# A change to a kernel

A Trainium2 kernel in Tile. Each change is traced through the code before it is run; then its result is given, and at the end why.

## The inputs

From the reference program:

~~~python
D_MODEL = 1024
BATCH = 1
SEQ = 512
DEPTH = 2
GRID_W = 64
NORM_EPS = 1e-6
NA_HEADS = 8
NA_HEAD_DIM = 64
NA_WIDTH = NA_HEADS * NA_HEAD_DIM
NA_KH_MAX = 8
NA_KW = 16
SSD_D_INNER = D_MODEL
SSD_HEAD_DIM = 64
SSD_HEADS = SSD_D_INNER // SSD_HEAD_DIM
SSD_GROUPS = 4
SSD_STATE = 128
SSD_CONV = 4
SSD_CHUNK = 128
SSD_CONV_DIM = SSD_D_INNER + 2 * SSD_GROUPS * SSD_STATE
DT_MIN = 0.001
DT_MAX = 0.1
EVEN_SPLITS = [NA_WIDTH, 2 * NA_WIDTH, 3 * NA_WIDTH,
               3 * NA_WIDTH + SSD_D_INNER,
               3 * NA_WIDTH + SSD_D_INNER + SSD_CONV_DIM]
EVEN_IN_WIDTH = 3 * NA_WIDTH + SSD_D_INNER + SSD_CONV_DIM + 2 * SSD_HEADS
EVEN_MIX_WIDTH = NA_WIDTH + SSD_D_INNER
GQA_HEADS = 16
GQA_KV_HEADS = 4
GQA_HEAD_DIM = 64
GQA_Q_WIDTH = GQA_HEADS * GQA_HEAD_DIM
GQA_KV_WIDTH = GQA_KV_HEADS * GQA_HEAD_DIM
ODD_IN_WIDTH = GQA_Q_WIDTH + 2 * GQA_KV_WIDTH
ROPE_THETA = 10000.0
Q_BLOCK = 128
FFN_HIDDEN = -(-8 * D_MODEL // (3 * 256)) * 256
N_ODD = DEPTH // 2
~~~

The reference program's inputs, by name, type and shape:

~~~text
x: float32 [1, 512, 1024]
even_mix_norm: float32 [1, 1024]
even_w_in: float32 [1, 1024, 4640]
na_q_norm: float32 [1, 64]
na_k_norm: float32 [1, 64]
na_rel_bias: float32 [1, 8, 15, 31]
ssd_conv_w: float32 [1, 4, 2048]
ssd_conv_b: float32 [1, 2048]
ssd_dt_bias: float32 [1, 2, 16]
ssd_A_log: float32 [1, 2, 16]
ssd_D: float32 [1, 16]
ssd_out_norm: float32 [1, 1024]
even_w_out: float32 [1, 1536, 1024]
odd_mix_norm: float32 [1, 1024]
odd_w_qkv: float32 [1, 1024, 1536]
gqa_q_norm: float32 [1, 64]
gqa_k_norm: float32 [1, 64]
odd_w_out: float32 [1, 1024, 1024]
ffn_norm: float32 [2, 1024]
ffn_w13: float32 [2, 1024, 5632]
ffn_w2: float32 [2, 2816, 1024]
~~~

## The kernel

This version passes the check below. Parts that the changes do not touch are left out, as marked.

~~~python
from contextlib import ExitStack
import numpy as np
import concourse.bass as bass
import concourse.tile as tile
from concourse import mybir
from concourse._compat import with_exitstack
F32 = mybir.dt.float32
F32R = mybir.dt.float32r
AF = mybir.ActivationFunctionType
ALU = mybir.AluOpType
AX = mybir.AxisListType
PSUM = bass.MemoryType.PSUM
DRAM = bass.MemoryType.DRAM
P = 128
S = 512
D = 1024
KB = D // P
EPS = 1e-6
GRID_W = 64
ROWS = S // GRID_W
NA_H = 8
NA_KW = 16
HD = 64
SSD_H = 16
SSD_G = 4
RG = SSD_H // SSD_G
NCH = 4
FFN_HIDDEN = 2816
HB = FFN_HIDDEN // P
GQ_H = 16
GQ_KV = 4
NEG = -1.0e30
NA_WIN = ((0, 1), (1, 2), (2, 3), (0, 3))
W2_SPLIT = (8, 8, 6)
NSLOT = 12
NA_QUOTA = (12, 12, 10, 10, 8, 8, 6, 6, 6, 6)
DT_STEP = 96
LEAD = (12, 12, 12, 0)
SSD_QUOTA = ((10, 8, 10, 2, 12), (10, 8, 10, 2, 12), (10, 8, 10, 2, 12), (10, 8, 10, 2, 12))
NORM_LAG = (12, 12, 6, 14)
SCRATCH = 2048
SHIFT = 136
PB, HLB = 6, 4
WARM = 10
WR, WH, WL = 2, 3, 3
LNEXP = "natural_log_exp_and_others"
_VEC = [("g_even", 8), ("g_ffn0", 8), ("g_odd", 8), ("g_ffn1", 8), ("conv_w", 64), ("conv_b", 16),
        ("out_norm", 8), ("dskip", 8), ("na_q", 1), ("na_k", 1), ("gq_q", 2), ("gq_k", 2),
        ("a_log", 32), ("dt_b", 32)]
VOFF = {}
_o = 0
for _n, _w in _VEC:
    VOFF[_n] = _o
    _o += _w
NVEC = _o
_CST = [("ident", 128), ("ones", 128), ("le", 128), ("ge", 128), ("bo64", 128), ("bo32", 128), ("sel", 2)]
COFF = {}
_o = 0
for _n, _w in _CST:
    COFF[_n] = _o
    _o += _w
NCST = _o
@with_exitstack
def encoder_kernel(ctx: ExitStack, tc: tile.TileContext, xt, vec, cst, rope, nab, w_v, w_qk, w_dt, w_ssd,
                   w_o0, w_t0, w_fa, w_fb, w_kv, w_gv, w_gq, w_o1, out):
    nc = tc.nc
    V, A, G, T = nc.vector, nc.scalar, nc.gpsimd, nc.tensor
    kp = ctx.enter_context(tc.tile_pool(name="kp", bufs=1))
    xpool = ctx.enter_context(tc.tile_pool(name="xpool", bufs=KB))
    sp = ctx.enter_context(tc.tile_pool(name="sp", bufs=NSLOT))
    xgpool = ctx.enter_context(tc.tile_pool(name="xgpool", bufs=2 * KB))
    wsp = ctx.enter_context(tc.tile_pool(name="wsp", bufs=1))
    sm = ctx.enter_context(tc.tile_pool(name="sm", bufs=3))
    dp = ctx.enter_context(tc.tile_pool(name="dp", bufs=1, space=DRAM))
    pp = ctx.enter_context(tc.tile_pool(name="pp", bufs=1, space=PSUM))
    V.memset(sm.tile([P, SHIFT], F32, name="shift", tag="shift", bufs=1)[:, 0:1], 0.0)
    BANKS = {"p": 2, "x": 1, "s": 2, "t": 2, "c": 1}
    turns = {"p": ["p", "p", "x"]}
    def bank(name, tag="p"):
        if tag in turns:
            turns[tag].append(turns[tag].pop(0))
            tag = turns[tag][-1]
        return pp.tile([P, S], F32, name=name, tag=f"p{tag}", bufs=BANKS[tag])
    def slot(name, dt=F32):
        return sp.tile([P, S], dt, name=name, tag="s")
    def xslot(name, dt=F32):
        return xpool.tile([P, S], dt, name=name, tag="x")
    def xgslot(name):
        return xgpool.tile([P, S], F32R, name=name, tag="xg")
    def laner(pool):
        def lane(name, tag, bufs, dt=F32, cols=S):
            return pool.tile([P, cols], dt, name=name, tag=tag, bufs=bufs)
        return lane
    def small(name, cols, bufs=3, parts=P, dt=F32):
        return sm.tile([parts, cols], dt, name=name, tag=f"sm_{name}", bufs=bufs)
    def f(ap):
        return ap.bitcast(F32)
    cstt = kp.tile([P, NCST], F32, name="cstt")
    vect = kp.tile([P, NVEC], F32, name="vect")
    epst = kp.tile([P, 1], F32, name="epst")
    V.memset(epst, EPS)
    def cs(n, w=None):
        o = COFF[n]
        return cstt[:, o:o + (w or dict(_CST)[n])]
    def vc(n, i=0, w=1):
        o = VOFF[n] + i
        return vect[:, o:o + w]
    ident, ones = cs("ident"), cs("ones")
    ones_r = kp.tile([P, P], F32R, name="ones_r")
    def sum_rows(ps, sq, name, eng=V):
        hi, lo = slot(f"{name}_qh", F32R), slot(f"{name}_ql", F32R)
        A.activation(hi, sq, AF.Copy)
        eng.tensor_tensor(lo, sq, f(hi), ALU.subtract)
        T.matmul(ps, ones_r, lo, start=True, stop=False)
        T.matmul(ps, ones_r, hi, start=False, stop=True)
    def load_w(src, cols, name, eng=None):
        hi = wsp.tile([P, 1024], F32R, name=f"{name}_h", tag="wh", bufs=WH)
        lo = wsp.tile([P, 1024], F32R, name=f"{name}_l", tag="wl", bufs=WL)
        raw = wsp.tile([P, 1024], F32, name=f"{name}_r", tag="wr", bufs=WR)[:, 0:cols]
        parts = src if isinstance(src, list) else [src]
        for n, part in enumerate(parts):
            w = cols // len(parts)
            nc.sync.dma_start(raw[:, n * w:(n + 1) * w], part)
        A.activation(hi[:, 0:cols], raw, AF.Copy)
        (eng or V).tensor_tensor(lo[:, 0:cols], raw, f(hi)[:, 0:cols], ALU.subtract)
        return hi, lo
    def mm3(ps, w, wc, x, xc, first, last, wn=P):
        (wh, wl), (xh, xl) = w, x
        a, b = slice(wc, wc + wn), xc
        T.matmul(ps, wl[:, a], xh[:, b], start=first, stop=False)
        T.matmul(ps, wh[:, a], xl[:, b], start=False, stop=False)
        T.matmul(ps, wh[:, a], xh[:, b], start=False, stop=last)
    ALL = slice(0, S)
    def stream(blocks, ahead):
        ws = []
        for n, (_, matmuls) in enumerate(blocks):
            while len(ws) < min(len(blocks), n + 1 + ahead):
                ws.append(blocks[len(ws)][0]())
            yield from matmuls(ws[n])
    def project(ps, src, xg, name, eng=None):
        w = load_w(src, 1024, name, eng)
        for k in range(KB):
            mm3(ps, w, k * P, xg[k], ALL, k == 0, k == KB - 1)
    def prep(xt, g, name, mk=xgslot):
        hi, lo = mk(f"{name}_xh"), mk(f"{name}_xl")
        A.activation(hi, xt, AF.Copy, scale=g)
        V.scalar_tensor_tensor(lo, xt, g, f(hi), ALU.mult, ALU.subtract)
        return hi, lo
    def accsq(acc, xt, name, eng=V):
        if acc is None:
            acc = slot(f"{name}_acc")
            A.activation(acc, xt, AF.Square)
            return acc
        sq = slot(f"{name}_sq")
        A.activation(sq, xt, AF.Square)
        eng.tensor_tensor(acc, acc, sq, ALU.add)
        return acc
    def rsqrt_wide(ps, inv, name):
        m = slot(f"{name}_m")
        A.activation(m, ps, AF.Identity, scale=inv, bias=epst)
        return rsqrt_tile(m, name)
    def rsqrt_tile(m, name):
        r = slot(f"{name}_r")
        t = slot(f"{name}_t")
        A.activation(r, m, AF.Ln)
        A.activation(r, r, AF.Exp, scale=-0.5)
        A.activation(t, r, AF.Square)
        V.tensor_tensor(t, t, m, ALU.mult)
        V.tensor_scalar(t, t, -0.5, 1.5, ALU.mult, ALU.add)
        V.tensor_tensor(r, r, t, ALU.mult)
        return r
    def rsqrt_small(m, r, t):
        A.activation(r, m, AF.Ln)
        A.activation(r, r, AF.Exp, scale=-0.5)
        V.tensor_tensor(t, r, r, ALU.mult)
        V.tensor_tensor(t, t, m, ALU.mult)
        V.tensor_scalar(t, t, -0.5, 1.5, ALU.mult, ALU.add)
        V.tensor_tensor(r, r, t, ALU.mult)
    def bcast_rstd(acc, name):
        ps = bank(f"{name}_ss", "c")
        sum_rows(ps, acc, name)
        return rsqrt_wide(ps, 1.0 / D, name)
    res = [None] * KB
    def even_mixer(lp):
        lane = laner(lp)
        def mixslot(name):
            return lane(name, "mix", 20, F32R)
# ... lines 188 to 191 left out
        for _ in range(WARM):
            T.matmul(warm[:, 0:P], zt, zt, start=True, stop=True)
        nc.sync.dma_start(vect, vec)
        xe, vws = [], []
        early = []
        for n in range(2):
            t = lp.tile([P, 6, S], F32R, name=f"early{n}", tag="grp", bufs=3)
            early += [t[:, i] for i in range(6)]
        early += [mixslot(f"early{n}") for n in range(12, 16)]
        for k in range(KB):
            res[k] = xslot(f"x{k}")
            nc.sync.dma_start(res[k], xt[k])
            c, kk = k // 2, k % 2
            if kk == 0:
                vws.append(wsp.tile([P, 1024], F32, name=f"wv{c}_r", tag="wr", bufs=WR))
            nc.sync.dma_start(vws[c][:, kk * S:(kk + 1) * S], w_v[c, :, kk * S:(kk + 1) * S])
        nc.sync.dma_start(cstt, cst)
        A.activation(ones_r, ones, AF.Copy)
        vps = [bank(f"vps{t}", "st"[t // 2]) for t in range(4)]
        wrap = [[slot(f"wrap{i}_{j}", F32R) for j in range(2)] for i in range(2)]
        acc = None
        for k in range(KB):
            c, kk = k // 2, k % 2
            xe.append(prep(res[k], vc("g_even", k), f"e{k}", lambda name: early.pop(0)))
            if kk == 0:
                wh = wsp.tile([P, 1024], F32R, name=f"wv{c}_h", tag="wh", bufs=WH)
                wl = wsp.tile([P, 1024], F32R, name=f"wv{c}_l", tag="wl", bufs=WL)
            ws_ = slice(kk * S, (kk + 1) * S)
            A.activation(wh[:, ws_], vws[c][:, ws_], AF.Copy)
            V.tensor_tensor(wl[:, ws_], vws[c][:, ws_], f(wh)[:, ws_], ALU.subtract)
            for i in range(2):
                wt, w0_ = wrap[i][k // 4], (k % 4) * P
# ... lines 224 to 226 left out
            for t in (1, 2, 3, 0):
                if t:
                    parts.append((t, *(x_[:, t * P - 64:t * P + 64] for x_ in xe[k])))
                else:
                    parts.append((t, *(w_[k // 4][:, (k % 4) * P:(k % 4 + 1) * P] for w_ in wrap)))
            for n in range(3):
                for t, xh, xl in parts:
                    x_, w_ = ((xh, wh), (xl, wh), (xh, wl))[n]
                    T.matmul(vps[t], x_, w_[:, ws_], start=k + n == 0, stop=k == KB - 1 and n == 2)
        for k in range(KB):
            acc = accsq(acc, res[k], "e")
        pst = bank("rstdt", "c")
        for t in range(1, 4):
            T.matmul(pst[:, t:t + 1], acc[:, t * P - 64:t * P + 64], ones[:, 0:1], start=True, stop=True)
        T.matmul(pst[0:64, 0:1], acc[:, 448:512], ones[:, 0:1], start=True, stop=True)
        T.matmul(pst[64:128, 0:1], acc[:, 0:64], ones[:, 0:1], start=True, stop=True)
        rt, rtm, rtt = small("rt", 8, 1), small("rtm", 4, 1), small("rtt", 4, 1)
        V.tensor_scalar(rtm, pst[:, 0:4], 1.0 / D, EPS, ALU.mult, ALU.add)
        rsqrt_small(rtm, rt[:, 0:4], rtt)
        V.tensor_copy(rt[0:64, 4:8], rt[64:128, 0:4])
        V.tensor_copy(rt[64:128, 4:7], rt[0:64, 1:4])
        V.tensor_copy(rt[64:128, 7:8], rt[0:64, 0:1])
        rstd = bcast_rstd(acc, "rp")
        vt = []
        for t in range(4):
            v = slot(f"vt{t}")
            A.activation(v, vps[t], AF.Copy, scale=rt[:, t:t + 1])
            vt.append(v)
        rs2 = small("rs2", 4, 1)
        V.tensor_tensor(rs2, rt[:, 4:8], rt[:, 4:8], ALU.mult)
        def v3(t):
            return t.rearrange("p (a h) -> p a h", a=4)
        def pi(t):
            return t.rearrange("p (r g c) -> p g r c", r=8, g=8, c=8)
        def cols(t):
            return t.rearrange("p (g r c) -> p g r c", r=8, g=8, c=8)
        xn = []
        def normalise(k):
            t = slot(f"n{k}")
            V.tensor_tensor(pi(t), cols(res[k]), cols(rstd), ALU.mult)
            xn.append(prep(t, vc("g_even", k), f"n{k}"))
        HALF = slice(0, 64), slice(64, 128)
        def qk_matmuls(w, name):
            qk_bank.append(bank(name))
            for k in range(KB):
                mm3(qk_bank[-1], w, k * P, xe[k], ALL, k == 0, k == KB - 1)
                yield
        def q_block(w, b):
            yield from qk_matmuls(w, f"qps{b}")
            normalise(2 * b)
            normalise(2 * b + 1)
# ... lines 278 to 319 left out
        def qk_blocks(b):
            yield lambda: load_w(w_qk[b], 1024, f"wq{b}"), lambda w: q_block(w, b)
            yield lambda: load_w(w_qk[4 + b], 1024, f"wk{b}"), lambda w: k_block(w, b)
# ... lines 323 to 384 left out
        W = NCH * 32
# ... lines 386 to 388 left out
        cumd = dp.tile([2, 16, S], F32, name="cumd")
        ecumd = dp.tile([2, 16, S], F32, name="ecumd")
        def d3v(t):
            return t.rearrange("p (c h) -> p c h", c=NCH)
        def dt_path():
            dps = bank("dps")
            raw = wsp.tile([P, 1024], F32, name="wdt_r", tag="wr", bufs=WR)[:, 0:S]
            wdt = wsp.tile([P, 1024], F32R, name="wdt_h", tag="wh", bufs=WH)[:, 0:KB * 96]
# ... lines 397 to 455 left out
        def conv(ps, cb, o):
            A.activation(o, ps, AF.Identity, scale=vc("conv_w", cb * 4 + 2), bias=vc("conv_b", cb))
            for j in (0, 1, 3):
                a, b = max(0, 2 - j), min(S, S + 2 - j)
                V.scalar_tensor_tensor(o[:, a:b], ps[:, a + j - 2:b + j - 2], vc("conv_w", cb * 4 + j), o[:, a:b],
                                       ALU.mult, ALU.add)
        def ssd_blocks(g):
            gt = lp.tile([P, 6, S], F32, name=f"grp{g}", tag="grp", bufs=3)
            conv_cols = (8 + g, 12 + g, 2 * g, 2 * g + 1)
            def matmuls(w, i):
                ps = bank(f"g{g}_{i}")
                for k in range(KB):
                    mm3(ps, w, k * P, xn[k], ALL, k == 0, k == KB - 1)
                    yield
                if i > 3:
                    A.activation(gt[:, i], ps, AF.Copy)
                else:
                    conv(ps, conv_cols[i], gt[:, i])
                if i == 3:
                    si = A.activation(gt, gt, AF.Silu)
                    with tc.issue_after(si.ins):
                        with tc.high_priority():
                            A.preload_act_table_set(LNEXP)
                    ready[g] = gt
# ... lines 480 to 482 left out
        def c4(t):
            return t.rearrange("p (c l) -> p c l", c=NCH)
        def ssd_group(g, gt):
# ... lines 486 to 516 left out
            H = lane(f"H{g}", "hs", 1, cols=3 * S).rearrange("p (n d h e) -> p n d h e", n=3, d=2, h=RG)
# ... lines 518 to 535 left out
            for i in range(2):
                yd = bank(f"yd{g}_{i}", "c")
                es = []
                for hh in range(2):
# ... lines 540 to 546 left out
                    def per_chunk(t):
                        return t[:, :, 16 + h:17 + h].to_broadcast([P, NCH, P])
# ... lines 549 to 551 left out
                    if em:
                        G.tensor_tensor(c4(cbk), c4(cbk), per_chunk(d3v(cum)), ALU.subtract)
                    for c in range(NCH):
                        cc = slice(c * P, (c + 1) * P)
                        jf, jb = c * 32 + h, c * 32 + 16 + h
                        A.activation(m[:, cc], cbl[:, cc], AF.Copy, scale=dt[:, jf:jf + 1])
                        if not mm:
                            V.scalar_tensor_tensor(m[:, cc], cbg[:, cc], dt[:, jb:jb + 1], m[:, cc],
                                                   ALU.mult, ALU.add)
                        A.activation(e[:, cc], cf[:, cc], AF.Identity, bias=ncum[:, jf:jf + 1])
                        if not em:
                            V.scalar_tensor_tensor(e[:, cc], cbk[:, cc], cum[:, jb:jb + 1], e[:, cc],
                                                   ALU.subtract, ALU.min)
                    if mm:
                        V.tensor_tensor(m, m, mb, ALU.add)
                    if em:
                        V.tensor_tensor(e, e, cbk, ALU.min)
                    A.activation(e, e, AF.Exp)
                    V.tensor_tensor(e, e, m, ALU.mult)
                    es.append(e)
                yield 2 + 2 * i
                for c in range(NCH):
                    for hh, e in enumerate(es):
                        T.matmul(yd[64 * hh:64 * hh + 64, c * P:(c + 1) * P],
                                 xtok[i][:, c * P + hh * 64:c * P + hh * 64 + 64], e[:, c * P:(c + 1) * P],
                                 start=True, stop=True)
                y = slot(f"y{g}_{i}")
                V.scalar_tensor_tensor(yd, xT[i], vc("dskip", 2 * g + i), yd, ALU.mult, ALU.add)
                for d in range(2):
                    yo = bank(f"yo{g}_{i}_{d}", "t")
                    ec = lane(f"ec{g}_{i}_{d}", "nb", 2)
                    for hh in range(2):
                        h = g * RG + 2 * i + hh
                        nc.sync.dma_start(ec[64 * hh:64 * hh + 64, :], ecumd[d, h:h + 1, :].to_broadcast([64, S]))
                    for n in range(3):
                        c = n + 1 if d == 0 else 2 - n
                        T.matmul(yo[:, c * P:(c + 1) * P], H[:, n, d, 2 * i:2 * i + 2], cT[:, c * P:(c + 1) * P],
                                 start=True, stop=True)
                    rng = slice(P, S) if d == 0 else slice(0, 3 * P)
                    V.tensor_tensor(ec[:, rng], yo[:, rng], ec[:, rng], ALU.mult)
                    V.tensor_tensor(yd[:, rng], yd[:, rng], ec[:, rng], ALU.add)
                V.tensor_tensor(y, yd, zs[i], ALU.mult)
                ys.append(y)
                if i == 0:
                    yield 3
            ssd_y[g] = ys
        ssd_y = {}
        def ssd_norm(g):
            ys = ssd_y[g]
            sqs = [slot(f"gsq{g}_{i}") for i in range(2)]
            for i in range(2):
                A.activation(sqs[i], ys[i], AF.Square)
            V.tensor_tensor(sqs[0], sqs[0], sqs[1], ALU.add)
            hi, lo = slot(f"gs{g}_qh", F32R), slot(f"gs{g}_ql", F32R)
            A.activation(hi, sqs[0], AF.Copy)
            V.tensor_tensor(lo, sqs[0], f(hi), ALU.subtract)
            yield
            gs = bank(f"gs{g}", "s")
            T.matmul(gs, ones_r, lo, start=True, stop=False)
            T.matmul(gs, ones_r, hi, start=False, stop=True)
            r = rsqrt_wide(gs, 1.0 / 256, f"gn{g}")
            for i in range(2):
                yn = slot(f"yn{g}_{i}")
                V.tensor_tensor(cols(yn), pi(ys[i]), pi(r), ALU.mult)
                ssd_out[2 * g + i] = prep(yn, vc("out_norm", 2 * g + i), f"so{g}_{i}",
                                          mixslot if g < 3 else xgslot)
        def out_blocks():
            for trio in (range(3), range(3, 6), range(6, KB)):
                ps = {}
                for o in trio:
                    ps[o] = bank(f"oA{o}")
                    w = load_w(w_o0[o, :, 0:8 * P], 8 * P, f"wo{o}", V)
                    for k in range(8):
                        mm3(ps[o], w, k * P, (ctx_n + ssd_out)[k], ALL, k == 0, False)
                        yield
                w = load_w([w_o0[o, :, 8 * P:10 * P] for o in trio], 256 * len(trio), f"wq{trio[0]}", V)
                for n, o in enumerate(trio):
                    res[o] = xslot(f"xr{o}")
                    nc.sync.dma_start(res[o], xt[o])
                    for k in range(2):
                        mm3(ps[o], w, (2 * n + k) * P, ssd_out[4 + k], ALL, False, k == 1)
                        yield
                    V.tensor_tensor(res[o], res[o], ps[o], ALU.add)
        blocks = [t for b in range(4) for t in qk_blocks(b)] + [t for g in range(SSD_G) for t in ssd_blocks(g)]
        def both():
            yield from stream(blocks, 1)
            yield from out_blocks()
        fill = both()
        steps, later = [0], []
        def run(n):
            for _ in range(n):
                next(fill, None)
                steps[0] += 1
                if steps[0] == DT_STEP:
                    dt_path()
                if later and steps[0] >= later[0][0]:
                    next(later.pop(0)[1], None)
        run(32)
        for i in range(10):
            n = NA_QUOTA[i]
            cuts = (0, (n + 2) // 3, (2 * n + 2) // 3, n)
            if i < 8:
                while steps[0] < 16 * (i // 2 + 1) + 1:
                    run(1)
                na_scores(i)
            run(cuts[1])
            if i >= 2:
                na_values(i - 2)
            run(cuts[2] - cuts[1])
            if 1 <= i < 9:
                na_transposes(i - 1)
            run(cuts[3] - cuts[2])
        with tc.manual_schedule(engines={mybir.EngineType.PE}):
            for g in range(SSD_G):
                while steps[0] < 64 + 48 * (g + 1) + LEAD[g]:
                    run(1)
                for at in ssd_group(g, ready[g]):
                    run(SSD_QUOTA[g][at])
                norm = ssd_norm(g)
                next(norm)
                later.append((steps[0] + NORM_LAG[g], norm))
            while later:
                run(1)
            for _ in fill:
                pass
        mix = ctx_n + ssd_out
        tail(w_t0, mix[10:], "t0")
    def tail(src, blocks, name):
        ws = [load_w(src[i], 1024, f"w{name}_{i}") for i in range(2)]
        for o in range(KB):
            ps = bank(f"{name}_{o}")
            for k in range(2):
                mm3(ps, ws[o // 4], (o % 4 * 2 + k) * P, blocks[k], ALL, k == 0, k == 1)
            V.tensor_tensor(res[o], res[o], ps, ALU.add)
    def prep_all(gname, name):
        return [prep(res[k], vc(gname, k), f"{name}{k}") for k in range(KB)]
    def sumsq(name, eng=G):
        acc = None
        for k in range(KB):
            acc = accsq(acc, res[k], name, eng)
        return acc
    def ffn(layer, gname, hp):
        hlane = laner(hp)
        turns["f"] = ["p", "s", "t", "x", "s", "t", "p"]
        def fbank(name):
            return bank(name, "f")
        xg = prep_all(gname, f"f{layer}")
        hb = []
        rstd = None
        for i in range(HB):
            gp, up = fbank(f"fg{layer}_{i}"), fbank(f"fu{layer}_{i}")
            project(gp, w_fa[layer, 2 * i], xg, f"wfg{layer}_{i}")
            project(up, w_fa[layer, 2 * i + 1], xg, f"wfu{layer}_{i}")
            if i == 0:
                rstd = bcast_rstd(sumsq(f"f{layer}", V), f"fr{layer}")
            g, s = slot(f"g{layer}_{i}"), slot(f"s{layer}_{i}")
            V.tensor_tensor(g, gp, rstd, ALU.mult)
            A.activation(s, g, AF.Silu)
            V.tensor_tensor(g, up, rstd, ALU.mult)
            V.tensor_tensor(g, g, s, ALU.mult)
            hi, lo = hlane(f"hh{layer}_{i}", "h", 2 * HB, F32R), hlane(f"hl{layer}_{i}", "h", 2 * HB, F32R)
            A.activation(hi, g, AF.Copy)
            V.tensor_tensor(lo, g, f(hi), ALU.subtract)
            hb.append((hi, lo))
        for o in range(KB):
            ps = fbank(f"fo{layer}_{o}")
            k0 = 0
            for j, n in enumerate(W2_SPLIT):
                w = load_w(w_fb[layer, o, :, k0 * P:(k0 + n) * P], n * P, f"wf2{layer}_{o}_{j}")
                for k in range(n):
                    mm3(ps, w, k * P, hb[k0 + k], ALL, k0 + k == 0, k0 + k == HB - 1)
                k0 += n
            V.tensor_tensor(res[o], res[o], ps, ALU.add)
            if layer == 1:
                nc.sync.dma_start(out[o], res[o])
    def odd_mixer(op):
        lane = laner(op)
        tc.keep_in_program_order(A.preload_act_table_set(LNEXP))
        xg = prep_all("g_odd", "o")
        cost, sint = slot("cost"), slot("sint")
        nc.scalar.dma_start(cost, rope[0])
        nc.scalar.dma_start(sint, rope[1])
        def rope_tabs(gn, name, scale=1.0):
            tabs = []
            for tab, gi in ((cost, 0), (sint, 1), (sint, 0), (cost, 1)):
                t = slot(f"{name}_tab")
                V.tensor_scalar(t, tab, vc(gn, gi), scale, ALU.mult, ALU.mult)
                tabs.append(t)
            return tabs
        def rotate(pa, pb, tabs, name):
            outs = []
            for n, (ta, tb, op) in enumerate(((tabs[0], tabs[1], ALU.subtract), (tabs[2], tabs[3], ALU.add))):
                a, b = slot(f"{name}_ra{n}"), slot(f"{name}_rb{n}")
                V.tensor_tensor(a, pa, ta, ALU.mult)
                V.tensor_tensor(b, pb, tb, ALU.mult)
                V.tensor_tensor(a, a, b, op)
                outs.append(a)
            return outs
        def sslot(name):
            return slot(name, F32R)
        def split(t, name, mk=sslot, eng=V):
            hi, lo = mk(f"{name}_sh"), mk(f"{name}_sl")
            A.activation(hi, t, AF.Copy)
            eng.tensor_tensor(lo, t, f(hi), ALU.subtract)
            return hi, lo
        def stack(dst, parts, r):
            for n, src in enumerate(parts):
                nc.sync.dma_start(f(dst)[32 * n:32 * n + 32], f(src)[32 * r:32 * r + 32])
        ktab = rope_tabs("gq_k", "kt")
        pa, pb = bank("kpa"), bank("kpb")
        project(pa, w_kv[0], xg, "wka")
        project(pb, w_kv[1], xg, "wkb")
        acc = sumsq("o")
        ksq = [slot(f"oksq{n}") for n in range(2)]
        for n, ps in enumerate((pa, pb)):
            A.activation(ksq[n], ps, AF.Square)
        V.tensor_tensor(ksq[0], ksq[0], ksq[1], ALU.add)
        ra, rb = rotate(pa, pb, ktab, "k")
        pst = bank("orst", "c")
        for t in range(4):
            T.matmul(pst[:, t:t + 1], acc[:, t * P:(t + 1) * P], ones[:, 0:1], start=True, stop=True)
        rt, rtm, rtt = small("ort", 4, 1), small("ortm", 4, 1), small("ortt", 4, 1)
        V.tensor_scalar(rtm, pst[:, 0:4], 1.0 / D, EPS, ALU.mult, ALU.add)
        rsqrt_small(rtm, rt, rtt)
        ss = bank("oss", "c")
        T.matmul(ss, ones, acc, start=True, stop=True)
        em = slot("oem")
        V.tensor_scalar(em, ss, EPS / D, EPS * EPS, ALU.mult, ALU.add)
        def head_rstd(sq, name):
            ps = bank(f"{name}_ss", "s")
            T.matmul(ps, cs("bo32"), sq, start=True, stop=True)
            m = slot(f"{name}_m")
            V.scalar_tensor_tensor(m, ps, 1.0 / HD, em, ALU.mult, ALU.add)
            return rsqrt_tile(m, name)
        r = head_rstd(ksq[0], "ok")
        for t in (ra, rb):
            V.tensor_tensor(t, t, r, ALU.mult)
        ka, kb_ = (lane(f"kab{n}", "pt", HLB, F32R, 2 * S).rearrange("p (s n) -> p s n", s=2) for n in range(2))
        for t, src in ((ka, ra), (kb_, rb)):
            A.activation(t[:, 0], src, AF.Copy)
            V.tensor_tensor(t[:, 1], src, f(t[:, 0]), ALU.subtract)
        KHL = []
        def stack_k(j):
            t = lane(f"K{j}", "kv", GQ_KV, F32R, 2 * S).rearrange("p (s n) -> p s n", s=2)
            stack(t, (ka, kb_, ka, kb_), j)
            KHL.append(t)
# ... lines 798 to 800 left out
        def ctxslot(name):
            return lane(name, "ctx", 12, F32R)
        later = []
        def after(steps, fn):
            later.append([steps, fn])
        def step(flush=False):
            for item in list(later):
                item[0] -= 1
                if flush or item[0] <= 0:
                    later.remove(item)
                    item[1]()
        def q_blocks(g, eng):
            banks = []
            def matmuls(w):
                banks.append(bank(f"q{g}_{len(banks)}"))
                for k in range(KB):
                    mm3(banks[-1], w, k * P, xg[k], ALL, k == 0, k == KB - 1)
                    yield
                sq = slot(f"oqsq{g}_{len(banks)}")
                A.activation(sq, banks[-1], AF.Square)
                sqs.append(sq)
                if len(sqs) == 2:
                    V.tensor_tensor(sqs[0], sqs[0], sqs[1], ALU.add)
                    after(4, lambda: q_finish(g, banks, sqs[0]))
            sqs = []
            for n in range(2):
                yield (lambda n=n: load_w(w_gq[2 * g + n], 1024, f"wq{g}_{n}", eng)), matmuls
        def q_finish(g, banks, sq):
            ra, rb = rotate(*banks, qtab, f"q{g}")
            r = head_rstd(sq, f"oq{g}")
            eng = G if g else V
            for t in (ra, rb):
                V.tensor_tensor(t, t, r, ALU.mult)
            (ah, al), (bh, bl) = split(ra, f"qa{g}", eng=eng), split(rb, f"qb{g}", eng=eng)
            QS = []
            for j in range(4):
# ... lines 837 to 841 left out
        def scores(i):
            h, u = divmod(i, 2)
            g, j = divmod(h, 4)
            QS = qs_of[g]
            pr = []
            for t in (2 * u, 2 * u + 1):
                sps = bank(f"os{h}_{t}", "s")
                T.matmul(sps, QS[j][:, t * P:(t + 1) * P], KHL[g][:, 1], start=True, stop=False)
                T.matmul(sps, QS[j][:, t * P:(t + 1) * P], KHL[g][:, 0], start=False, stop=True)
                mx, sums = small("omx", 1, 6), small("osum", 1, 6)
                V.tensor_reduce(mx, sps, AX.X, ALU.max, negate=True)
                p_ = lane(f"op{h}_{t}", "p", PB)
                A.activation(p_, sps, AF.Exp, bias=mx, accum_out=sums)
# ... lines 855 to 858 left out
        def transposes(i, kp):
            pr = probs[i]
            pt = bank(f"opt{i}_{kp}", "t")
            for a in range(2):
                for n in range(2):
                    T.transpose(pt[:, a * 256 + n * P:a * 256 + (n + 1) * P],
                                pr[n][:, (2 * kp + a) * P:(2 * kp + a + 1) * P], ident)
            hl = lane(f"opt{i}_{kp}", "pt", HLB, F32R, 2 * S)
            A.activation(hl[:, 0:S], pt, AF.Copy)
            V.tensor_tensor(hl[:, S:2 * S], pt, f(hl[:, 0:S]), ALU.subtract)
            trans[i, kp] = hl
        def values(i, kp):
# ... lines 871 to 889 left out
            if j % 2 == 1:
                ctxb[h // 2] = split(cx, f"cx{h}", xgslot if h >= 12 else ctxslot, V if h >= 14 else G)
        def out_blocks(part):
            def matmuls(w, half):
                while ctxb[2 * part + 1] is None:
                    yield
                for o in range(4 * half, 4 * half + 4):
                    ps = bank(f"o1{part}_{o}")
                    for k in range(2):
                        mm3(ps, w, (o % 4 * 2 + k) * P, ctxb[2 * part + k], ALL, k == 0, k == 1)
                        yield
                    V.tensor_tensor(res[o], res[o], ps, ALU.add)
            for half in range(2):
                yield (lambda half=half: load_w(w_o1[part, half], 1024, f"wo{part}_{half}", G)), \
                    (lambda w, half=half: matmuls(w, half))
        def run(gen, n=None):
            for _ in (gen if n is None else range(n)):
                if n is not None:
                    next(gen, None)
                step()
        run(stream(list(q_blocks(0, V)), 1))
        wv = []
        for c in range(4):
            hi, lo = ctxslot(f"wgvh{c}"), ctxslot(f"wgvl{c}")
            if c % 2 == 0:
                raw = wsp.tile([P, 1024], F32, name=f"wgv{c}_r", tag="wr", bufs=WR)
# ... lines 916 to 939 left out
        blocks = (list(q_blocks(1, G)) + list(q_blocks(2, G)) + list(q_blocks(3, G))
                  + [b for part in range(3) for b in out_blocks(part)])
# ... lines 942 to 963 left out
    with tc.tile_pool(name="lp", bufs=1, reuse_waits="tile") as lp:
        even_mixer(lp)
    with tc.tile_pool(name="hp0", bufs=1, reuse_waits="tile") as hp:
        ffn(0, "g_ffn0", hp)
    with tc.tile_pool(name="op", bufs=1, reuse_waits="tile") as op:
        odd_mixer(op)
    with tc.tile_pool(name="hp1", bufs=1, reuse_waits="tile") as hp:
        ffn(1, "g_ffn1", hp)
_INS = ["xt", "vec", "cst", "rope", "nab", "w_v", "w_qk", "w_dt", "w_ssd", "w_o0", "w_t0", "w_fa", "w_fb",
        "w_kv", "w_gv", "w_gq", "w_o1"]
def _tiles(w, cols=P):
    k, n = w.shape
    return np.ascontiguousarray(w.reshape(k // P, P, n // cols, cols).transpose(2, 1, 0, 3)).reshape(
        n // cols, P, (k // P) * cols)
def _out_tiles(w):
    k = w.shape[0] - 2 * P
    t = w[k:].reshape(2, P, 2, 4, P).transpose(2, 1, 3, 0, 4).reshape(2, P, 1024)
    return _tiles(w[:k]), t
def _consts():
    i = np.arange(P)
    ident = np.eye(P)
    le = i[:, None] <= i[None, :]
    ge = i[:, None] >= i[None, :]
    bo64 = (i[:, None] // 64) == (i[None, :] // 64)
    bo32 = (i[:, None] // 32) == (i[None, :] // 32)
    sel2 = (i[:, None] // 64) == np.arange(2)[None, :]
    return np.concatenate([ident, np.ones((P, P)), le, ge, bo64, bo32, sel2], 1).astype(np.float32)
def _order():
    r8 = np.arange(8)
    return (r8[None, :, None] * GRID_W + r8[:, None, None] * 8 + r8[None, None, :]).reshape(-1)
def _rope():
    t = _order()
    row = (t // GRID_W).astype(np.float32)
    col = (t % GRID_W).astype(np.float32)
    ad = HD // 2
    fr = np.power(np.float32(10000.0), -(np.arange(0, ad, 2, dtype=np.float32) / np.float32(ad))).astype(np.float32)
    ang = np.concatenate([row[:, None] * fr, col[:, None] * fr], -1).astype(np.float32)
    return np.stack([np.tile(np.cos(ang).T, (4, 1)), np.tile(np.sin(ang).T, (4, 1))]).astype(np.float32)
def _layout(x):
# ... lines 1003 to 1014 left out
    v["na_q"] = np.tile(x["na_q_norm"][0], 2)[:, None]
    v["na_k"] = np.tile(x["na_k_norm"][0], 2)[:, None]
    v["gq_q"] = np.tile(x["gqa_q_norm"][0].reshape(32, 2), (4, 1))
    v["gq_k"] = np.tile(x["gqa_k_norm"][0].reshape(32, 2), (4, 1))
    v["a_log"] = np.tile(x["ssd_A_log"][0].reshape(1, 32), (P, 1))
    v["dt_b"] = np.tile(x["ssd_dt_bias"][0].reshape(1, 32), (P, 1))
# ... lines 1021 to 1054 left out
    a["w_fb"] = np.stack([_tiles(x["ffn_w2"][i]) for i in range(2)])
    w = x["odd_w_qkv"][0]
    def pairs(t):
        n = t.shape[1] // 256
        return np.ascontiguousarray(t.reshape(D, n, 4, 32, 2).transpose(0, 1, 4, 2, 3)).reshape(D, n * 256)
# ... lines 1060 to 1064 left out
def kernel(**inputs):
# ... lines 1066 to 1071 left out
    for name in _INS:
        a = lay[name]
        arrays[f"in_{name}"] = a
        args.append(nc.dram_tensor(f"in_{name}", a.shape, F32, kind="ExternalInput").ap())
    args.append(nc.dram_tensor("out_0", (KB, P, S), F32, kind="ExternalOutput").ap())
# ... lines 1077 to 1082 left out
~~~

## The check

Each version is built for the chip and then run in the instruction-level simulator with its race detector on. The run must end, and the outputs must be finite and agree with the reference within bounds. A version can fail by a data race, a semaphore race, a deadlock, NaN or inf, wrong values, a read of memory that it has not written, or a refusal by the build. The simulator fills memory that was never written with NaN and refuses most reads of bytes that still belong to an earlier tile. Tile gives a tile its slot at its first write; tiles of one tag take their slots in the order in which the code first writes them, while other ready work may be reordered; a deadlock over slots is found when the kernel is built.

## Change 1, to the kernel above

~~~diff
--- before.py
+++ after.py
@@ -31,7 +31,7 @@
 GQ_KV = 4
 NEG = -1.0e30
 NA_WIN = ((0, 1), (1, 2), (2, 3), (0, 3))
-W2_SPLIT = (8, 8, 6)
+NCL, MID, UA = 4, 13, 1
 NSLOT = 12
 NA_QUOTA = (12, 12, 10, 10, 8, 8, 6, 6, 6, 6)
 DT_STEP = 96
@@ -124,12 +124,12 @@
         A.activation(hi[:, 0:cols], raw, AF.Copy)
         (eng or V).tensor_tensor(lo[:, 0:cols], raw, f(hi)[:, 0:cols], ALU.subtract)
         return hi, lo
-    def mm3(ps, w, wc, x, xc, first, last, wn=P):
+    def mm3(ps, w, wc, x, xc, first, last, wn=P, skip=False):
         (wh, wl), (xh, xl) = w, x
         a, b = slice(wc, wc + wn), xc
-        T.matmul(ps, wl[:, a], xh[:, b], start=first, stop=False)
-        T.matmul(ps, wh[:, a], xl[:, b], start=False, stop=False)
-        T.matmul(ps, wh[:, a], xh[:, b], start=False, stop=last)
+        T.matmul(ps, wl[:, a], xh[:, b], start=first, stop=False, skip_group_check=skip)
+        T.matmul(ps, wh[:, a], xl[:, b], start=False, stop=False, skip_group_check=skip)
+        T.matmul(ps, wh[:, a], xh[:, b], start=False, stop=last, skip_group_check=skip)
     ALL = slice(0, S)
     def stream(blocks, ahead):
         ws = []
@@ -693,37 +693,227 @@
     def ffn(layer, gname, hp):
         hlane = laner(hp)
         turns["f"] = ["p", "s", "t", "x", "s", "t", "p"]
+        H = S // 2
+        LOH, HIH = slice(0, H), slice(H, S)
+        LW, HW = slice(0, S), slice(S, 2 * S)
         def fbank(name):
             return bank(name, "f")
-        xg = prep_all(gname, f"f{layer}")
-        hb = []
-        rstd = None
-        for i in range(HB):
-            gp, up = fbank(f"fg{layer}_{i}"), fbank(f"fu{layer}_{i}")
-            project(gp, w_fa[layer, 2 * i], xg, f"wfg{layer}_{i}")
-            project(up, w_fa[layer, 2 * i + 1], xg, f"wfu{layer}_{i}")
-            if i == 0:
-                rstd = bcast_rstd(sumsq(f"f{layer}", V), f"fr{layer}")
-            g, s = slot(f"g{layer}_{i}"), slot(f"s{layer}_{i}")
-            V.tensor_tensor(g, gp, rstd, ALU.mult)
-            A.activation(s, g, AF.Silu)
-            V.tensor_tensor(g, up, rstd, ALU.mult)
-            V.tensor_tensor(g, g, s, ALU.mult)
-            hi, lo = hlane(f"hh{layer}_{i}", "h", 2 * HB, F32R), hlane(f"hl{layer}_{i}", "h", 2 * HB, F32R)
-            A.activation(hi, g, AF.Copy)
-            V.tensor_tensor(lo, g, f(hi), ALU.subtract)
-            hb.append((hi, lo))
-        for o in range(KB):
-            ps = fbank(f"fo{layer}_{o}")
-            k0 = 0
-            for j, n in enumerate(W2_SPLIT):
-                w = load_w(w_fb[layer, o, :, k0 * P:(k0 + n) * P], n * P, f"wf2{layer}_{o}_{j}")
-                for k in range(n):
-                    mm3(ps, w, k * P, hb[k0 + k], ALL, k0 + k == 0, k0 + k == HB - 1)
-                k0 += n
-            V.tensor_tensor(res[o], res[o], ps, ALU.add)
-            if layer == 1:
-                nc.sync.dma_start(out[o], res[o])
+        def copy(dst, src, scale=1.0):
+            A.activation(dst, src, AF.Copy, scale=scale)
+        def rest(lo, t, hi):
+            V.tensor_tensor(lo, t, f(hi), ALU.subtract)
+        def split(t, hi, lo):
+            copy(hi, t)
+            rest(lo, t, hi)
+        def pair_of(name, tag, bufs, cols=S):
+            return [hlane(f"{name}{n}{layer}", f"{tag}{n}", bufs, F32R, cols) for n in "hl"]
+        def part(p, cols):
+            return [t[:, cols] for t in p]
+        hb = [None] * HB
+        def hidden(i):
+            mk = (lambda name: hlane(name, "h", 8, F32R)) if i < NCL or 12 <= i < 16 else xgslot
+            hb[i] = [mk(f"h{n}{layer}_{i}") for n in "hl"]
+            return hb[i]
+        def load_fa(n):
+            return load_w(w_fa[layer, n], 1024, f"wf{layer}_{n}")
+        xb, x1, t12, t34 = [], [], [], []
+        def forms(k, r):
+            n = f"{layer}_{k}"
+            xa, xc, ta, tb = (slot(f"{m}{n}") for m in ("xa", "xc", "ta", "tb"))
+            V.scalar_tensor_tensor(xa, res[k], vc(gname, k), r, ALU.mult, ALU.mult)
+            if k % 2 == 0:
+                x1.append(pair_of(f"xa{n}", "xa", 2))
+            cut = part(x1[k // 2], slice(k % 2 * H, k % 2 * H + H))
+            copy(cut[0], xa[:, LOH])
+            V.scalar_tensor_tensor(xc, res[k + 4], vc(gname, k + 4), r, ALU.mult, ALU.mult)
+            b4, t1, t3 = (pair_of(f"{m}{n}", m, 4) for m in ("xb", "ta", "tb"))
+            copy(b4[0], xc)
+            V.tensor_tensor(ta[:, LOH], xa[:, HIH], xa[:, LOH], ALU.subtract)
+            V.tensor_tensor(ta[:, HIH], xc[:, HIH], ta[:, LOH], ALU.subtract)
+            copy(t1[0], ta)
+            V.tensor_tensor(tb[:, LOH], xc[:, HIH], xa[:, HIH], ALU.subtract)
+            V.tensor_tensor(tb[:, HIH], xc[:, LOH], ta[:, HIH], ALU.subtract)
+            copy(t3[0], tb)
+            rest(cut[1], xa[:, LOH], cut[0])
+            rest(b4[1], xc, b4[0])
+            rest(t1[1], ta, t1[0])
+            rest(t3[1], tb, t3[0])
+            xb.append(b4)
+            t12.append(t1)
+            t34.append(t3)
+        def product(ps, w, x, first=False):
+            for k in range(4):
+                if x is x1:
+                    xs, xc = x1[k // 2], slice(k % 2 * H, k % 2 * H + H)
+                else:
+                    xs, xc = x[0][k], x[1]
+                mm3(ps, w, k * P, xs, xc, first and k == 0, k == 3, skip=True)
+        class Fast:
+            def __init__(self, i):
+                self.i, self.n = i, f"{layer}_{i}"
+            def load(self):
+                n = self.n
+                self.gr = wsp.tile([P, 1024], F32, name=f"gr{n}", tag="wr", bufs=WR)
+                self.ur = hlane(f"ur{n}", "ur", 2, F32, 1024)
+                nc.sync.dma_start(self.gr, w_fa[layer, 2 * self.i])
+                nc.sync.dma_start(self.ur, w_fa[layer, 2 * self.i + 1])
+            def w0(self):
+                n, gr, ur = self.n, self.gr, self.ur
+                self.wg = [wsp.tile([P, 1024], F32R, name=f"g{m}{n}", tag=f"w{m}", bufs=b)
+                           for m, b in (("h", WH), ("l", WL))]
+                self.s = [slot(f"s{m}{n}") for m in range(4)]
+                copy(self.wg[0], gr)
+                V.tensor_tensor(self.s[0], gr[:, LW], ur[:, LW], ALU.subtract)
+                V.tensor_tensor(self.s[1], ur[:, LW], ur[:, HW], ALU.add)
+            def w1(self):
+                V.tensor_tensor(self.s[2], self.s[1], self.gr[:, LW], ALU.subtract)
+                rest(self.wg[1], self.gr, self.wg[0])
+            def w2(self):
+                V.tensor_tensor(self.s[3], self.gr[:, HW], self.s[2], ALU.subtract)
+                self.w32 = pair_of(f"sa{self.n}", "ss", 3, 1024)
+                copy(self.w32[0][:, LW], self.s[0])
+                copy(self.w32[0][:, HW], self.s[2])
+            def w3(self):
+                rest(self.w32[1][:, LW], self.s[0], self.w32[0][:, LW])
+                rest(self.w32[1][:, HW], self.s[2], self.w32[0][:, HW])
+            def w4(self):
+                self.w14 = pair_of(f"sb{self.n}", "ss", 3, 1024)
+                copy(self.w14[0][:, LW], self.s[1])
+                copy(self.w14[0][:, HW], self.s[3])
+                rest(self.w14[1][:, LW], self.s[1], self.w14[0][:, LW])
+            def w5(self):
+                rest(self.w14[1][:, HW], self.s[3], self.w14[0][:, HW])
+            def w6(self):
+                self.wu = pair_of(f"ua{self.n}", "ua", UA)
+                split(self.ur[:, HW], *self.wu)
+            def weights(self):
+                for w in (self.w0, self.w1, self.w2, self.w3, self.w4, self.w5, self.w6):
+                    w()
+            def p1(self):
+                n = self.n
+                self.pa, self.pb, self.pc = (fbank(f"f{m}{n}")[:, 0:H] for m in "abc")
+                self.a, self.b, self.u, self.g = (slot(f"{m}{n}") for m in ("sa", "sb", "up", "sl"))
+                product(self.pa, part(self.wg, LW), x1, True)
+            def c11(self):
+                V.tensor_tensor(self.b[:, HIH], self.pc, self.a[:, LOH], ALU.add)
+                A.activation(self.g[:, LOH], self.b[:, HIH], AF.Silu)
+            def p3(self):
+                product(self.pa, part(self.w14, HW), (xb, HIH))
+            def c12(self):
+                A.activation(self.g[:, HIH], self.pa, AF.Silu)
+                V.tensor_tensor(self.u, self.u, self.g, ALU.mult)
+            def h0(self):
+                copy(hidden(self.i)[0], self.u)
+            def h1(self):
+                rest(hb[self.i][1], self.u, hb[self.i][0])
+            def run(self, prev, nxt):
+                if prev:
+                    prev.c11()
+                if nxt:
+                    nxt.w0()
+                self.p1()
+                copy(self.a[:, LOH], self.pa)
+                if nxt:
+                    nxt.w1()
+                if prev:
+                    prev.p3()
+                    prev.c12()
+                if nxt:
+                    nxt.w2()
+                product(self.pb, part(self.w32, LW), (t34, LOH), True)
+                copy(self.b[:, LOH], self.pb)
+                if prev:
+                    prev.h0()
+                if nxt:
+                    nxt.w3()
+                if prev:
+                    prev.h1()
+                product(self.pa, part(self.w32, HW), (t12, HIH))
+                copy(self.a[:, HIH], self.pa)
+                if nxt:
+                    nxt.w4()
+                product(self.pb, self.wu, (t34, HIH))
+                V.tensor_tensor(self.u[:, LOH], self.pb, self.a[:, HIH], ALU.add)
+                if nxt:
+                    nxt.w5()
+                    nxt.w6()
+                product(self.pa, part(self.w14, LW), (t12, LOH))
+                V.tensor_tensor(self.u[:, HIH], self.pa, self.b[:, LOH], ALU.add)
+                product(self.pc, part(self.wg, HW), (xb, LOH), True)
+        def down(lo, hi, splits, final, side):
+            banks = {}
+            def matmuls(o, j, k0, n):
+                def go(w):
+                    if j == 0:
+                        banks[o] = fbank(f"fo{layer}_{o}_{lo}")
+                    for k in range(k0, k0 + n):
+                        mm3(banks[o], w, (k - k0) * P, hb[k], ALL, k == lo, k == hi - 1)
+                    if j == len(splits) - 1:
+                        V.tensor_tensor(res[o], res[o], banks[o], ALU.add)
+                        if final and layer == 1:
+                            nc.sync.dma_start(out[o], res[o])
+                    yield
+                return go
+            blocks = []
+            for o in range(KB):
+                k0 = lo
+                for j, n in enumerate(splits):
+                    blocks.append((lambda o=o, j=j, k0=k0, n=n: load_w(
+                        w_fb[layer, o, :, k0 * P:(k0 + n) * P], n * P, f"wf2{layer}_{o}_{lo}_{j}"),
+                        matmuls(o, j, k0, n)))
+                    k0 += n
+            n = 0
+            for _ in stream(blocks, 1):
+                for fn in side.get(n, ()):
+                    fn()
+                n += 1
+        with tc.manual_schedule(engines={mybir.EngineType.PE, mybir.EngineType.DVE, mybir.EngineType.Activation}):
+            ws = [load_fa(0), load_fa(1)]
+            xg, acc = [], None
+            for k in range(KB):
+                xg.append(prep(res[k], vc(gname, k), f"f{layer}{k}"))
+                acc = accsq(acc, res[k], f"f{layer}", V)
+            rstd = None
+            banks = []
+            for i in range(NCL):
+                nxt = []
+                gp, up = fbank(f"fg{layer}_{i}"), fbank(f"fu{layer}_{i}")
+                for n, ps in enumerate((gp, up)):
+                    for k in range(KB):
+                        mm3(ps, ws[n], k * P, xg[k], ALL, k == 0, k == KB - 1)
+                    if i + 1 < NCL:
+                        nxt.append(load_fa(2 * i + 2 + n))
+                    if i == 0 and n == 0:
+                        rstd = bcast_rstd(acc, f"fr{layer}")
+                g, s = slot(f"g{layer}_{i}"), slot(f"s{layer}_{i}")
+                V.tensor_tensor(g, gp, rstd, ALU.mult)
+                A.activation(s, g, AF.Silu)
+                V.tensor_tensor(g, up, rstd, ALU.mult)
+                V.tensor_tensor(g, g, s, ALU.mult)
+                split(g, *hidden(i))
+                forms(i, rstd)
+                ws = nxt
+            fast = [Fast(i) for i in range(NCL, HB)]
+            fast[0].load()
+            down(0, NCL, (NCL,), False, {0: [fast[0].weights]})
+            fast[1].load()
+            prev = None
+            for n, p in enumerate(fast):
+                nxt = fast[n + 1] if n + 1 < len(fast) else None
+                p.run(prev, nxt)
+                prev = p
+                if p.i == MID:
+                    def fin(p=p):
+                        p.c11()
+                        p.p3()
+                        p.c12()
+                        p.h0()
+                        p.h1()
+                    down(NCL, 12, (8,), False, {0: [fin]})
+                    prev = None
+                if n + 2 < len(fast):
+                    fast[n + 2].load()
+            down(12, HB, (5, 5), True, {0: [lambda: (prev.c11(), prev.p3(), prev.c12(), prev.h0(), prev.h1())]})
     def odd_mixer(op):
         lane = laner(op)
         tc.keep_in_program_order(A.preload_act_table_set(LNEXP))
~~~

### Trace

1. The diff in order.
   - `W2_SPLIT` goes; `NCL, MID, UA = 4, 13, 1` comes.
   - `mm3` gains `skip`, passed as `skip_group_check`.
   - `ffn` is rewritten. Blocks 0..3 use plain products, and `forms` builds tags xa, xb, ta, tb. `Fast` uses tags wr, wh, wl, ur, ss, ua, s and three half banks. `down` runs in three parts: 0..4, 4..12, 12..22. Tag h shrinks from 44 to 8 buffers, and xg also holds hidden tiles. PE, DVE and Activation are held in manual order.

2. Algebra. Let A = [[G1,G2],[U1,U2]] and B = [[xa lo, xa hi],[xc lo, xc hi]].
   - `s[0]`=G1-U1, `s[1]`=U1+U2, `s[2]`=U1+U2-G1, `s[3]`=G2-s2.
   - `ta` lo = T1 = xa hi-xa lo; `ta` hi = T2 = xc hi-T1; `tb` lo = T3 = xc hi-xa hi; `tb` hi = xc lo-T2 = -T4.
   - `pa`=G1·xa lo, saved in `a` lo. `pb`=s0·T3, saved in `b` lo. `pa`+=s2·T2, saved in `a` hi.
   - `pb`+=U2·(-T4), so `u` lo = pb + a hi, which expands to U1·xa lo + U2·xc lo.
   - `pa`+=s1·T1, and `u` hi = pa + b lo is up, high half.
   - `pc`=G2·xc lo; plus `a` lo it is gate, low half. `p3` adds s3·xc hi, giving gate, high half.
   Signs agree with the seven-product scheme. The norm factor is inside `xa` and `xc`, so its absence later is correct.

3. Indices. `product` takes `w[:, k*P:(k+1)*P]` for k 0..3. `part(self.wg, LW)` covers contraction tiles 0..3, HW covers 4..7, matching `res[k]` and `res[k + 4]`. `x1[k // 2]` holds two k per 512 columns, both halves written by `copy` and `rest` for k=0..3. `wu` is 512 columns wide and is indexed to 512. No unwritten bytes are read.

4. Do the PSUM groups survive the mid-sum reads? `pa` starts with first=True at k=0 in P1; later products have start=False. The Trainium skill's PSUM page says first_mm clears only the bank's bits, and that a later matmul without it adds where bits are set. Each of pa, pb, pc has its own bank, so no other start clears them. Hardware allows a synchronised read in mid-group, `product` passes `skip=True` on every matmul of these sums, and Tile orders each copy between PE writes. `c11` and the `u` adds each have one PSUM input. Closed.

5. Banks. `turns["f"]` lists p,s,t,x,s,t,p: two p, two s, two t, one x, so each request takes a bank of the same tag as the request seven before. Fast n takes 3n..3n+2. In run n+1, `p1` writes request 3n+3 before `prev.p3`; it displaces 3n-4, which ended earlier. At MID, o=0 of `down` takes one more before `fin`, still only four after pa. Closed.

6. wh, three buffers. During `down(0, NCL, ...)` block 0 and block 1 are loaded, block 0 is multiplied, then `fast[0].weights` takes the third. Block 2 takes block 0's buffer; at most n, n+1 and wg stay. At MID, wg of 13 ends at the `pc` product inside `run`, since `p3` reads `w14`; wg of 14 plus two blocks make three. Closed.

7. wr, two buffers. `fast[0].load()` writes gr0, read only by `weights` after block 1's load. Sequence: gr0, raw0, raw1. Would raw1 wait for gr0, whose readers stand later in the manual DVE order? Allocation is from a free pool, and raw0 is freed by its two readers. The old `rstd` held one "s" slot over all 22 blocks while the others turned, which shows that any free slot serves. Closed.

8. ss, three pairs. Entering run 1: w14_0, w32_1, w14_1. `nxt.w2` needs a pair after `prev.p3`, which frees w14_0. `nxt.w4` comes after `product(self.pa, part(self.w32, HW), ...)`, freeing w32_1. In run 0 w32_1 takes the third free pair. At MID `fin` frees w14 of 13, and run 10 resembles run 0. ua, one pair: `w6` follows `product(self.pb, self.wu, ...)`. ur, two: ur2 is loaded after `w6` of fast 1. Each order avoids a cycle.

9. s, twelve slots. In a middle run: prev u and g, four weight forms, then a, b, u; `g` is first written in the next `c11`, by which time the forms are done. At most ten. First blocks: rstd, g, s and four in `forms`, seven. No shortage.

10. Hidden tiles. i=0..3 take all eight h buffers; i=12..15 rewrite them after `down(0, 4)`. i=4..11 take 16 xg buffers after the last `xg` product at i=3. hb16 is written in run 17, after `down(4, 12)` at 13. In the final `down` with (5, 5), block 0 reads hb 12..16 and block 1 reads 17..21; hb21 is written by the side call after block 0. Data exist in time.

11. res. `forms(3, rstd)` reads `res[3]` and `res[7]` before the first add of `down`, on the same ordered DVE. Parts 0..3, 4..11, 12..21 cover each hidden block once. `out[o]` is sent only after the final part. Values hold.

12. Space. hp in KiB: h 16, xa 8, xb 16, ta 16, tb 16, ur 8, ss 24, ua 4 = 108, or 110592 bytes. Outside: kp about 4448, xpool 16384, sp 24576, xgpool 32768, wsp 32768 = 110944. The printed sm tiles are about 1152. Sum 222688. The skill's SBUF page gives 229376 per partition, less 16 KiB scratch by default. That default would leave about 208 KiB, too little. `SCRATCH = 2048` suggests a smaller carveout, at most 227328, leaving at most 4640 bytes for small tiles in left-out lines. Its use is in `kernel`, partly left out, so this remains open.

13. Engine legality. F32R results are written by ACT and DVE, as `load_w` does; no GpSimd operand and no DMA touches PSUM. DVE operands in the changed `ffn` all start at partition 0. Nothing is illegal in the printed lines.

14. Weighing. Arithmetic, banks and tag orders close. The riskiest access is gr0 held in wr across block loads, closed by free-pool allocation; the wu pair is closed by `w6` after its product. The remaining doubt is the tight SBUF total, a possible build refusal. The forecast is a pass.

Verdict before the run: it passes the check (chance of passing: 80 in 100).

### Result

The version passed the check.

## Why change 1 passed

A near version deadlocked:

~~~text
DeadlockException: Deadlock detected!
Tile ur0_6_4448 (needed by I-4450, InstDMACopy from kernel.py::759) is waiting for a slot of tag 'ur' of pool 'hp0' (bufs=2); all of that tag's slots are held by ur0_4_4140, ur0_5_4144.
Tile wf20_0_0_0_r_4149 (needed by I-4150, InstDMACopy from kernel.py::123) is waiting for a slot of tag 'wr' of pool 'wsp' (bufs=2); all of that tag's slots are held by gr0_4_4139, gr0_5_4143.
If the tiles on a line above must be live at the same time, raise bufs= for their tag or give some of them another tag.
  line 1267, in kernel: with _tile.TileContext(nc) as tc:
~~~

From that version to this one:

~~~diff
--- before.py
+++ after.py
@@ -896,12 +896,10 @@
             fast = [Fast(i) for i in range(NCL, HB)]
             fast[0].load()
+            down(0, NCL, (NCL,), False, {0: [fast[0].weights]})
             fast[1].load()
-            down(0, NCL, (NCL,), False, {0: [fast[0].weights]})
             prev = None
             for n, p in enumerate(fast):
                 nxt = fast[n + 1] if n + 1 < len(fast) else None
                 p.run(prev, nxt)
-                if n + 2 < len(fast):
-                    fast[n + 2].load()
                 prev = p
                 if p.i == MID:
@@ -914,4 +912,6 @@
                     down(NCL, 12, (8,), False, {0: [fin]})
                     prev = None
+                if n + 2 < len(fast):
+                    fast[n + 2].load()
             down(12, HB, (5, 5), True, {0: [lambda: (prev.c11(), prev.p3(), prev.c12(), prev.h0(), prev.h1())]})
     def odd_mixer(op):
~~~

The weakest place is tag `wr`, two buffers, during `down(0, NCL, (NCL,), False, {0: [fast[0].weights]})`. `stream(blocks, 1)` loads blocks 0 and 1 and multiplies block 0 before the side call. `gr` of fast 0, read only in `w0` to `w2`, therefore holds one `wr` slot until that side call. One slot remains: raw 0 takes it, the copy and subtract in `load_w` free it, raw 1 follows.

This works because `fast[1].load()` now stands after `down`. In the near version it stood before. The message shows `wr` held by `gr0_4_4139` and `gr0_5_4143`, with `wf20_0_0_0_r_4149` waiting. Neither could be freed: their readers stand later than block 0's split in the DVE and Activation order that `manual_schedule` keeps, and that split needs the raw tile. The `ur0_6_4448` line is likely a consequence: `ur0_4_4140` is last read in `w6`, behind the same stop.

The rule, that a tile waits while all slots of its tag are held, comes from the message; the reader order comes from the code. The moved `fast[n + 2].load()` was not run alone. At `MID` the earlier position would leave one `wr` slot, since `gr` of 14 is read out inside `run`, so it probably did not cause this deadlock.

On a chip. No chip run of this version is shown, and a pass in the simulator leaves that open.

The trace in hindsight. The forecast was right. Step 7 decided it: its order "gr0, raw0, raw1" with two slots is the true one, and raw 0 is freed by its two readers. It did not name the line placing `fast[1].load()` after `down`, without which gr of both fast blocks fill the tag. One count in the trace is false, without effect: step 5 says "four after pa" at `MID`, but only `pb`, `pc` and the bank of o=0 are requested after `pa` before `fin`, which is three, still below seven. In step 9 the bound "At most ten" holds; its own list gives nine. Step 12 recounts to 110592 + 110944 + 1152 = 222688 bytes, and 4640 bytes below 227328. It left open how the partly omitted `kernel` uses `SCRATCH`; the pass settles that the build found room. Step 7 inferred free-slot allocation from the old `rstd`; the message's "all of that tag's slots are held by" supports it.

To carry over. When a prefetch shares a tag with a loop of loads under a manual engine order, count the prefetched tiles whose readers come after the loop's first load; at least one slot must remain for the loop.
